# A change to a kernel

A Trainium2 kernel in raw Bass. Each change is traced through the code before it is run; then its result is given, and at the end why.

## The inputs

From the reference program:

~~~python
D_MODEL = 1024
BATCH = 1
SEQ = 256
DEPTH = 2
CHUNK = 64
N_MIXERS = 2
N_CONV_LAYERS = (DEPTH + 1) // 2
N_MLA_LAYERS = DEPTH // 2
CONV_WIDTH = 31
MLA_HEADS = 8
MLA_NOPE = 128
MLA_ROPE = 64
MLA_V = 128
MLA_Q_RANK = 384
MLA_KV_RANK = 256
ROPE_THETA = 10000.0
Q_BLOCK = 128
PEER_HEADS = 8
PEER_N_KEYS = 128
PEER_N_EXPERTS = PEER_N_KEYS * PEER_N_KEYS
PEER_D_QUERY = 256
PEER_TOPK = 16
PEER_TOKEN_BLOCK = 128
LN_EPS = 1e-5
RMS_EPS = 1e-6
DEEPNORM_ALPHA = (2 * DEPTH) ** 0.25
DEEPNORM_BETA = (8 * DEPTH) ** -0.25
kernel_name = 'hybrid_conv_mla_peer_deepnorm'
_drawn_inputs = setup_inputs
def setup_inputs(seed: int = 0) -> dict:
    key = jax.random.key(seed)
    ks = jax.random.split(key, 32)
    f32 = jnp.float32
    D, L, Lc, Lm = D_MODEL, DEPTH, N_CONV_LAYERS, N_MLA_LAYERS
    nrm = lambda k, shape, s: jax.random.normal(k, shape, f32) * s
    gain = lambda k, shape: 1.0 + 0.02 * jax.random.normal(k, shape, f32)
    x = jax.random.normal(ks[0], (BATCH, SEQ, D), f32)
    offsets = jax.random.randint(ks[1], (BATCH, 1), 0, 4096, dtype=jnp.int32)
    positions = offsets + jnp.arange(SEQ, dtype=jnp.int32)[None, :]
    return {
        'x': x,
        'positions': positions,
        'conv_w_in': nrm(ks[2], (Lc, D, 2 * D), D ** -0.5),
        'conv_b_in': nrm(ks[3], (Lc, 2 * D), 0.02),
        'conv_w_dw': nrm(ks[4], (Lc, CONV_WIDTH, D), CONV_WIDTH ** -0.5),
        'conv_b_dw': nrm(ks[5], (Lc, D), 0.02),
        'conv_ln_g': gain(ks[6], (Lc, D)),
        'conv_ln_b': nrm(ks[7], (Lc, D), 0.02),
        'conv_w_out': nrm(ks[8], (Lc, D, D), D ** -0.5 * DEEPNORM_BETA),
        'conv_b_out': nrm(ks[9], (Lc, D), 0.02),
        'mla_w_in': nrm(ks[10], (Lm, D, MLA_Q_RANK + MLA_KV_RANK + MLA_ROPE), D ** -0.5),
        'mla_q_norm': gain(ks[11], (Lm, MLA_Q_RANK)),
        'mla_kv_norm': gain(ks[12], (Lm, MLA_KV_RANK)),
        'mla_w_uq': nrm(ks[13], (Lm, MLA_Q_RANK, MLA_HEADS * (MLA_NOPE + MLA_ROPE)), MLA_Q_RANK ** -0.5),
        'mla_w_uk': nrm(ks[14], (Lm, MLA_KV_RANK, MLA_HEADS * MLA_NOPE), MLA_KV_RANK ** -0.5),
        'mla_w_uv': nrm(ks[15], (Lm, MLA_KV_RANK, MLA_HEADS * MLA_V), MLA_KV_RANK ** -0.5 * DEEPNORM_BETA),
        'mla_w_out': nrm(ks[16], (Lm, MLA_HEADS * MLA_V, D), (MLA_HEADS * MLA_V) ** -0.5 * DEEPNORM_BETA),
        'peer_w_q': nrm(ks[17], (L, D, PEER_HEADS * PEER_D_QUERY), D ** -0.5),
        'peer_sub_keys': nrm(ks[18], (L, 2, PEER_N_KEYS, PEER_D_QUERY // 2), (PEER_D_QUERY // 2) ** -0.5),
        'peer_u': nrm(ks[19], (L, PEER_N_EXPERTS, D), D ** -0.5),
        'peer_v': nrm(ks[20], (L, PEER_N_EXPERTS, D), DEEPNORM_BETA),
        'ln1_g': gain(ks[21], (L, D)),
        'ln1_b': nrm(ks[22], (L, D), 0.02),
        'ln2_g': gain(ks[23], (L, D)),
        'ln2_b': nrm(ks[24], (L, D), 0.02),
    }
def setup_inputs(seed=0):
    import zlib
    import numpy as np
    out = dict(_drawn_inputs(seed))
    spreads = {}
    factors = {'mla_q_norm': 8.0, 'mla_kv_norm': 8.0}
    for name, (base, spread) in spreads.items():
        noise = np.random.default_rng([zlib.crc32(name.encode()), seed]).standard_normal(out[name].shape)
        drawn = base * np.exp(spread * noise) if base else spread * noise
        out[name] = __import__('jax').numpy.asarray(drawn.astype(out[name].dtype))
    for name, factor in factors.items():
        out[name] = (out[name] * factor).astype(out[name].dtype)
    return out
~~~

## The kernel

This version passes the check below. Parts that the changes do not touch are left out, as marked.

~~~python
from contextlib import ExitStack
import concourse.bass as bass
from concourse import mybir
F32 = mybir.dt.float32
F32R = mybir.dt.float32r
F16 = mybir.dt.float16
I32 = mybir.dt.int32
U32 = mybir.dt.uint32
ACT = mybir.ActivationFunctionType
ALU = mybir.AluOpType
AX = mybir.AxisListType
P = 128
D = 1024
T = 256
HALVES = T // P
KD = D // P
DEPTH = 2
# ... lines 18 to 20 left out
TAPS = 31
# ... lines 22 to 35 left out
PER_GROUP = KD // GROUPS
# ... lines 37 to 43 left out
PH = 8
NKEYS = 128
TOPK = 16
# ... lines 47 to 64 stand in the diff
OUT_EARLY = (12, 15, 19)
# ... lines 66 to 73 stand in the diff
_g = 0
for _name, _n in STREAM:
# ... lines 76 to 79 left out
PROJECTED = {"wq0": KD}
# ... lines 81 to 83 left out
PARTS = 2
PART = KD // PARTS
# ... lines 86 to 88 left out
C_BIN, C_BDW, C_LNG, C_LNB, C_TAPS = 0, 2 * KD, 3 * KD, 4 * KD, 5 * KD
CONV_COLS = 5 * KD + KD * TAPS
M_FREQ = KQ + KKV
MLA_COLS = KQ + KKV + 1
# ... lines 93 to 99 stand in the diff
for _n, _room in enumerate((91, 99, 107, 44, 52)):
    far("conv_out", RING + _n, _room)
for _n, _room in enumerate((64, 75, 83, 0)):
    far("wq0", _n, _room)
U_FAR, U_FAR_FROM = (40, 48, 56), 9
for _layer in range(DEPTH):
    for _i in range(U_FAR_FROM, EARLY):
        _k = (_i - U_FAR_FROM) % (len(U_FAR) + RING)
# ... lines 108 to 121 stand in the diff
    far("wq1", _n, _room)
OUT_LOWS_POOL = [FIRST["conv_out"] + _n for _n in (1, 2, 3, 4, 5, 7)]
USED_BEFORE = {}
# ... lines 125 to 131 stand in the diff
    n = c - FIRST["v0"] if c < FIRST["mla_in"] else c - FIRST["v1"]
    return min(_g - 1, c + RING + max(0, n - GROW_FROM + 1) // GROW_EVERY)
# ... lines 134 to 140 stand in the diff
    first = bank_of(EARLY + 2 * pair)
    return slice(first, first + 2)
# ... lines 143 to 149 stand in the diff
        def sem(name):
            return ctx.enter_context(nc.semaphore(name))
# ... lines 152 to 158 stand in the diff
        xT_high, xT_low = xT[:, :, 0, :], xT[:, :, 1, :]
        cross = sb("cross", [P, 2, T])
        x = sb("x", [P, HALVES, D])
        aux = sb("aux", [P, 3 * D])
        ident = sb("ident", [P, P])
        ones = sb("ones", [P, P])
        index2 = sb("index2", [P, BATCHES, 2, BATCH, 2], F16)
        gate2 = sb("gate2", [P, BATCHES, 2, BATCH, 2], F16)
        iota16 = sb("iota16", [P, P], F16)
# ... lines 168 to 178 stand in the diff
        value_gate = room(52, KD * T).rearrange("p (k t) -> p k t", k=KD)
        padded = room(14, KD * ROW).rearrange("p (k t) -> p k t", k=KD)
        conv = room(24, KD * T).rearrange("p (k t) -> p k t", k=KD)
        rows_n = room(32, HALVES * D).rearrange("p (h n) -> p h n", h=HALVES)
# ... lines 183 to 198 left out
        gate_scaled = room(90, T)
# ... lines 200 to 208 left out
        chosen = aux[:, 16 * P:16 * P + 3 * T].rearrange("p (q t) -> p q t", q=3)
# ... lines 210 to 228 left out
        att_st = room(72, 64)
        uq_w = room(74, 12 * KQ * P).rearrange("p (j k c) -> p j k c", k=KQ, c=P)
# ... lines 231 to 239 stand in the diff
        first_landed = sem("first_half_block_landed")
        second_landed = sem("second_half_block_landed")
# ... lines 242 to 249 left out
        ln_in = [sem(f"ln_rows_in_{n}") for n in range(2 * DEPTH)]
# ... lines 251 to 255 left out
        a_high = sem("a_high_made")
        a_low = sem("a_low_made")
# ... lines 258 to 283 left out
        chosen_ok = sem("experts_chosen")
# ... lines 285 to 287 left out
        cross_ok = sem("cross_products_copied")
        sum_ok = sem("cross_products_added")
# ... lines 290 to 318 left out
        att_t = sem("attention_transposed")
        att_c = sem("attention_probsT")
# ... lines 321 to 326 stand in the diff
        def high_at(c):
            if c in FAR:
                return far_homes[:, FAR[c]:FAR[c] + 4, :].rearrange("p b t -> p (b t)")
# ... lines 330 to 334 left out
        def group_bank(h, g):
            bank = ((work[:, 0, :], y[:, 2, :], work[:, 1, :], y[:, 3, :]),
                    (work[:, 2, :], work[:, 0, :], work[:, 3, :], work[:, 1, :]))[h][g]
            return bank[:, 0:PER_GROUP * P].rearrange("p (k t) -> p k t", t=P)
        def row_bank(h, k):
            at = k % PART * P
# ... lines 341 to 343 left out
        def row_group(h, g):
            if g == GROUPS - 1:
                return y[:, 0, PER_GROUP * h * P:PER_GROUP * (h + 1) * P]
            at = PER_GROUP * g % PART * P
            return work[:, 2 * h + PER_GROUP * g // PART, at:at + PER_GROUP * P]
        def tap(k, w):
            at = C_TAPS + k * TAPS + w
            return conv_p[:, at:at + 1]
        def spread_gates(b):
            q = b % 2
# ... lines 354 to 364 stand in the diff
                sp.dma_start(raw[:, slot, :], src[c - FIRST[name]]).then_inc(landed[slot], 16)
            for part in range(X_PARTS):
                ks = slice(X_PART * part, X_PART * (part + 1))
                sp.dma_start(xT_in[:, ks, :], x_cols[:, ks, :]).then_inc(xT_in_ok[part], 16)
                if part < 2:
                    cols = slice(part * D // 2, (part + 1) * D // 2)
                    sp.dma_start(raw[:, 0, cols], blocks["conv_in"][0][:, cols]).then_inc(
                        (first_landed, landed[0])[part], 16)
            sp.wait_ge(first_landed, 16)
            for part, ready in ((0, second_landed), (1, landed[1])):
                cols = slice(part * D // 2, (part + 1) * D // 2)
                sp.dma_start(raw[:, 1, cols], blocks["conv_in"][1][:, cols]).then_inc(ready, 16)
            sp.wait_ge(landed[0], 16)
            load("conv_in", 2)
            sp.wait_ge(xT_in_ok[X_PARTS - 1], 16)
            sp.dma_start(conv_p, conv_par).then_inc(conv_par_in, 16)
# ... lines 381 to 388 stand in the diff
            for part in range(PARTS):
                cols = slice(part * D // PARTS, (part + 1) * D // PARTS)
                sp.wait_ge(x_ready[1], PARTS * (2 * DEPTH - 1) + part + 1)
# ... lines 392 to 398 stand in the diff
        @block.gpsimd
        def _(pool):
# ... lines 401 to 405 left out
            nc.gpsimd.memset(ident[:], 0.0).then_inc(pool_fill, 1)
# ... lines 407 to 413 left out
            pool.wait_ge(high_made, 1)
            nc.gpsimd.tensor_tensor(low[:, 0, right], raw[:, 0, right], high[:, 0, right].bitcast(F32),
                                    ALU.subtract).then_inc(low_made[0], 1)
            low_stage(3, FIRST["conv_out"] + 1)
            for w in range(2, TAPS):
# ... lines 419 to 422 left out
                nc.gpsimd.tensor_tensor(total, products[:, w - 2, :] if w < 4 else total, product,
                                        ALU.add).then_inc(pool_step, 1)
            pool.wait_ge(pool_step, TAPS - 2)
            nc.gpsimd.tensor_tensor(conv[:, POOL_CHUNK, :], pool_sums[:, 0, :], pool_sums[:, 1, :],
                                    ALU.add).then_inc(pool_conv, 1)
            for c in OUT_LOWS_POOL:
# ... lines 429 to 435 stand in the diff
                    nc.gpsimd.memset(k_masked, 0.0).then_inc(consts, 1)
# ... lines 437 to 439 left out
                    low_stage(FIRST["mla_out"] + RING, FIRST["wq1"] + LEAD["wq1"])
# ... lines 441 to 447 stand in the diff
                for c in (c0, c0 + 1):
                    wait_low(c)
# ... lines 450 to 471 stand in the diff
                        pe.wait_ge(emptied, c - BANKS + 1 - first + PROJECTED[name])
                elif name == "conv_in":
                    out_ = work[:, c % BANKS, 0:T]
                    if c >= BANKS:
                        chunk, gate = divmod(c - BANKS, 2)
                        pe.wait_ge(emptied if gate else glu_ok, chunk + 1)
                else:
                    out_ = work[:, c % RING, 0:T]
                    full = first + LEAD.get(name, 0)
                    if c >= full + RING:
                        pe.wait_ge(emptied, c - RING + 1 - full + PROJECTED[name])
                w_high, w_low = high_at(c), low_at(c)
                for k in range(KD):
# ... lines 485 to 490 left out
                    elif c in (0, 1) and k == PART:
# ... lines 492 to 498 stand in the diff
                        mm.then_inc(xT_free, 1)
                mm.then_inc(block_used, 1)
            def project_wide(name, c):
                full = FIRST[name] + LEAD[name]
                wait_low(c)
                if c >= full + RING:
                    pe.wait_ge(emptied, c - RING + 1 - full + PROJECTED[name])
                both = work[:, c % RING, :].rearrange("p (s t) -> p s t", s=2)
                w_high, w_low = high_at(c), low_at(c)
                for k in range(KD):
                    cols = slice(k * P, (k + 1) * P)
                    nc.tensor.matmul(both, w_high[:, cols], xT[:, k], start=(k == 0), stop=False)
                for k in range(KD):
                    cols = slice(k * P, (k + 1) * P)
                    mm = nc.tensor.matmul(both[:, 0, :], w_low[:, cols], xT_high[:, k, :],
                                          start=False, stop=(k == KD - 1))
                mm.then_inc(block_used, 1)
            def project(name, lo=0, hi=None, splits=None):
                first = FIRST[name]
                for c in range(first + lo, first + (hi or BLOCKS[name])):
                    project_block(name, c, splits if c == first else None)
            def lead(name, norm, h, blocks, width, out_, turn=False):
                rows = slice(h * P, (h + 1) * P)
                for m in blocks:
# ... lines 523 to 525 left out
                    w_high, w_low = high_at(c), low_at(c)
                    for n_in in range(D // width):
# ... lines 528 to 530 left out
                        cols = slice(n_in * width, (n_in + 1) * width)
# ... lines 532 to 535 left out
                    if h == HALVES - 1:
                        mm.then_inc(block_used, 1)
# ... lines 538 to 540 left out
            def turn_rows(dst, src, n):
                for j in range(n):
                    cols = slice(j * P, (j + 1) * P)
                    mm = nc.tensor.transpose(dst[:, cols], src[:, cols], ident[:])
                return mm
            def combine_block(a_slot, c, start, stop, halves=range(HALVES), sides=range(2)):
                w_high, w_low = high_at(c), low_at(c)
                for h in halves:
                    rows = slice(h * P, (h + 1) * P)
# ... lines 550 to 554 left out
                if HALVES - 1 in halves and 1 in sides:
# ... lines 556 to 561 stand in the diff
                    mm = part(n, (1,), (0,))
                mm.then_inc(y_left, 1)
                for i, n in enumerate(blocks):
# ... lines 565 to 567 left out
            def combine_tail(first, norm, wait_block, whole, wait_half=None):
                def part(n, halves, sides=range(2)):
                    return combine_block(n, first + n, whole and n == 0, n == TAIL - 1, halves, sides)
                for n in range(TAIL):
                    wait_block(first + n)
                    mm = part(n, (0,))
                mm.then_inc(y_half, 1)
                combine_second_half(part, norm, range(TAIL), TURN_AFTER[min(norm, 1)], wait_half)
# ... lines 576 to 645 left out
            for layer in range(DEPTH):
# ... lines 647 to 747 left out
                wq, norm = f"wq{layer}", 2 * layer
# ... lines 749 to 778 left out
                def spread(b):
                    before = batches_before(layer)
                    pe.wait_ge(hots_ok, before + b + 1)
                    if b >= 2:
                        pe.wait_ge(gated, before + b - 1)
                        pe.wait_ge(placed, before + b - 1)
                    q = b % 2
                    for t in range(BATCH):
                        cols = slice(t % 4 * NKEYS, (t % 4 + 1) * NKEYS)
# ... lines 788 to 794 left out
                for pair in range(PAIRS):
                    project_merged(layer, pair)
                    if pair in BATCH_OF:
                        spread(BATCH_OF[pair])
# ... lines 799 to 804 stand in the diff
                    wait_low(c)
                    pe.wait_ge(a_low, c + 1 - first + NKEYS * layer)
                for c in range(first, end_of[v] - TAIL):
                    wait_both(c)
                    combine_block((c - first) % KD, c, c == first, False)
                combine_tail(end_of[v] - TAIL, 2 * layer + 1, wait_both, False)
        @block.scalar
        def _(act):
            A = nc.scalar.activation
            def load_table(function, n):
                A(warm[:, n:n + 1], ones[:, 0:1], function)
            rounded = [0]
# ... lines 817 to 824 stand in the diff
            def highs_to(c):
                for n in range(rounded[0], c + 1):
                    make_high(n)
            def project(name, empty, first=0):
                g0 = FIRST[name]
                for c in range(g0 + first, end_of[name]):
                    act.wait_ge(block_used, c + 1)
                    highs_to(c + RING)
                    empty(c - g0, work[:, c % RING, 0:T])
            def ln_rows(n, rows=None):
                for r in rows or range(LN_ROWS[n]):
                    act.dma_start(aux[:, r * D:(r + 1) * D],
                                  ln_par[n, r:r + 1, :].to_broadcast([P, D])).then_inc(ln_in[n], 16)
            def std(n, h):
# ... lines 839 to 841 left out
                A(stats[:, 30 + h:31 + h], stats[:, 28 + h:29 + h], ACT.Sqrt).then_inc(std_ok, 1)
            def split_xT(n, h):
                for part in range(PARTS):
                    act.wait_ge(x_turned, PARTS * (HALVES * n + h) + part + 1)
                    A(xT_high[:, PART * part:PART * (part + 1), h * P:(h + 1) * P],
                      work[:, 2 * h + part, :].rearrange("p (k t) -> p k t", t=P),
                      ACT.Copy).then_inc(xT_hi_ok, 1)
# ... lines 849 to 942 left out
            for layer in range(DEPTH):
                if layer == 1:
# ... lines 945 to 975 left out
                    def exps(h):
                        act.wait_ge(att_m, h + 1)
                        for q in range(HALVES):
                            cols = slice(q * P, q * P + (q + 1) * P)
                            n = 4 * (h % 2) + q
                            mm = A(probs[:, h % 2, cols], probs[:, h % 2, cols], ACT.Exp,
                                   bias=att_st[:, n:n + 1], scale=SCALE,
                                   accum_out=att_st[:, 8 + n:9 + n])
# ... lines 984 to 1005 left out
                wq = f"wq{layer}"
                full = FIRST[wq] + LEAD[wq]
                norm_and_split(2 * layer, full + RING - 1)
                for h in range(HALVES):
                    if h == 0:
                        act.wait_ge(lead_mm, (1, 4)[layer])
                    else:
                        act.wait_ge(block_used, full)
                    A(lead_rows[:, h, :], y[:, 2 * h, :], ACT.Copy).then_inc(lead_copied, 1)
                for h in range(HALVES):
                    act.wait_ge(lead_turned, HALVES * layer + h + 1)
                    A(queryT[:, 0:LEAD[wq], h * P:(h + 1) * P],
                      y[:, 2 * h + 1, :].rearrange("p (j t) -> p j t", t=P), ACT.Copy).then_inc(lead_ok, 1)
                    if h == 0:
                        act.wait_ge(block_used, full + 1)
                        highs_to(full + RING)
                for c in range(full, end_of[wq]):
                    n = c - full
                    act.wait_ge(block_used, c + 1)
                    if n >= 2:
                        act.wait_ge(emptied, PROJECTED[wq] + n - 1)
                    A(cross[:, n % 2, :], work[:, c % RING, T:2 * T], ACT.Copy).then_inc(query_cross_ok, 1)
                    highs_to(c + RING)
                u0 = FIRST[f"u{layer}"]
                act.wait_ge(block_used, u0 + 1)
                make_high(u0 + RING)
                for n in range(HALVES * HP // 4):
                    act.wait_ge(score_mm, 8 * layer + n + 1)
# ... lines 1034 to 1055 stand in the diff
                        A(cand_v, cand_v, ACT.Exp).then_inc(expo_ok, 1)
                    gelu(n)
                    if n + 1 < EARLY:
                        act.wait_ge(block_used, u0 + n + 2)
                        highs_to(u0 + last_high_u(n + 1))
                act.wait_ge(chosen_ok, layer + 1)
                split_after(u0 + EARLY)
# ... lines 1063 to 1069 stand in the diff
                    act.wait_ge(block_used, n + 2)
                    copy_cross(pair)
                    if pair + 1 == PAIRS:
# ... lines 1073 to 1076 left out
                    if pair in BATCH_OF:
                        place(BATCH_OF[pair])
                    gelu_pair(pair)
                    if pair + 1 < PAIRS:
# ... lines 1081 to 1096 stand in the diff
                    for dst, src in ((pos_i, positions.to_broadcast([P, T])), (mla_p[:], mla_par)):
                        act.dma_start(dst, src).then_inc(mla_par_in, 16)
                act.wait_ge(emptied, PROJECTED[f"u{layer}"] + NKEYS)
                end = end_of[f"v{layer}"]
                for c in range(v0, end - TAIL):
                    if layer == 0 and c == v0 + TRIG_AT:
                        act.wait_ge(ang_ok, 1)
# ... lines 1104 to 1109 stand in the diff
                    a_hi(c + RING)
                    if c == end - TAIL - 1:
# ... lines 1112 to 1123 left out
        def _(dve):
            V = nc.vector
            count = [0]
            def step(ins):
                count[0] += 1
                ins.then_inc(v_step, 1)
                dve.wait_ge(v_step, count[0])
# ... lines 1131 to 1138 left out
            def layer_norm(n, h, end, bias_in=False, left=False):
                xs, ys = x[:, h, :], y[:, 2 * h:2 * h + 2, :].rearrange("p b n -> p (b n)")
                sides = [slice(m * D // 2, (m + 1) * D // 2) for m in range(2)]
                def add(cols):
# ... lines 1143 to 1273 left out
            def make_onehots(layer, b):
                q, before = b % 2, batches_before(layer)
                if b >= 2:
                    dve.wait_ge(spread_ok, before + b - 1)
# ... lines 1278 to 1291 left out
            def gate(layer, b):
                before = batches_before(layer)
# ... lines 1294 to 1330 stand in the diff
                    make_onehots(layer, b)
                    scale_onehots(layer, b)
                    low_stage(u0 + EARLY + b + 1, u0 + EARLY + b + 2)
                low_stage(u0 + EARLY + 3, u0 + EARLY + 4)
                for pair in range(PAIRS):
# ... lines 1336 to 1340 left out
                    make_low(dve, V, u0 + n + 4)
                    if b is not None:
                        gate(layer, b)
# ... lines 1344 to 1356 stand in the diff
                for n in range(1, RING):
                    a_lo(layer, n)
# ... lines 1359 to 1365 stand in the diff
                    if c == end - TAIL - 1:
                        for n in range(NKEYS - TAIL + RING, NKEYS):
                            a_lo(layer, n)
                    low_stage(done, last_high(c) + 1)
                    done = last_high(c) + 1
                low_stage(done, end)
                done = max(done, end)
# ... lines 1373 to 1642 left out
def kernel(x, positions, conv_w_in, conv_b_in, conv_w_dw, conv_b_dw, conv_ln_g, conv_ln_b,
# ... lines 1644 to 1649 left out
    arr = {k: np.asarray(v) for k, v in dict(
        x=x, positions=positions, conv_w_in=conv_w_in, conv_b_in=conv_b_in, conv_w_dw=conv_w_dw,
        conv_b_dw=conv_b_dw, conv_ln_g=conv_ln_g, conv_ln_b=conv_ln_b, conv_w_out=conv_w_out,
        conv_b_out=conv_b_out, mla_w_in=mla_w_in, mla_q_norm=mla_q_norm, mla_kv_norm=mla_kv_norm,
        mla_w_uq=mla_w_uq, mla_w_uk=mla_w_uk, mla_w_uv=mla_w_uv, mla_w_out=mla_w_out,
        peer_w_q=peer_w_q, peer_sub_keys=peer_sub_keys, peer_u=peer_u, peer_v=peer_v,
# ... lines 1656 to 1659 left out
    def moving(w):
        n = w.shape[1]
        rows = w.reshape(KD, P, n).transpose(1, 0, 2).reshape(P, KD * n // D, D)
# ... lines 1663 to 1700 left out
    ins = {
# ... lines 1702 to 1705 left out
        "diag": diag.reshape(P, len(PE_CHUNKS), TAPS * P),
        "mla_par": mla_par,
# ... lines 1708 to 1713 stand in the diff
        "mla_out": arr["mla_w_out"][0].reshape(KD, P, D),
        "wq": np.stack([queries_in(arr["peer_w_q"][n]) for n in range(DEPTH)]),
        "u": arr["peer_u"].reshape(DEPTH, experts // P, P, KD, P).transpose(0, 1, 4, 3, 2)
# ... lines 1717 to 1729 left out
~~~

## The check

Each version is built for the chip and then run in the instruction-level simulator with its race detector on. The run must end, and the outputs must be finite and agree with the reference within bounds. A version can fail by a data race, a semaphore race, a deadlock, NaN or inf, wrong values, a read of memory that it has not written, or a refusal by the build. The simulator fills memory that was never written with NaN and refuses most reads of bytes that still belong to an earlier tile.

## Change 1, to the kernel above

~~~diff
--- before.py
+++ after.py
@@ -47,18 +47,28 @@
 HP = 2 * PH
 LOWEST = -3.0e38
 RING = 3
+RAW = 3
 BANKS = 4
-EARLY = 35
+EARLY = 39
 PAIRS = (NKEYS - 1 - EARLY) // 2
-CHOSEN_AT = 33
-EXP_AT = 24
-PICK_LOWS = (27, 33)
+CHOSEN_AT = 37
+EXP_AT = 28
+PICK_LOWS = (31, 37)
 TALL, WIDE = 4, 4
 CANDS = TALL * TOPK + (TOPK - TALL) * WIDE
 BATCH = 8
-BATCHES = T // BATCH
+SIDE = 32
+DT = T - SIDE
+SIDE_AT = P - SIDE
+SIDE_GROUPS = P // SIDE
+SIDE_ROWS = PH * TOPK // SIDE_GROUPS
+SIDE_BUFS = 3
+SIDE_DOTS_AT = {2 + _d * 7 // 4: _d for _d in range(SIDE_ROWS)}
+SIDE_GELU_AT = 58
+SIDE_SUMS_AT = {60 + _d * 7 // 4: _d for _d in range(SIDE_ROWS)}
+BATCHES = DT // BATCH
 DENSE = 8
-PAIR_OF = [_b if _b < DENSE else DENSE + (_b - DENSE) * 3 // 2 for _b in range(BATCHES)]
+PAIR_OF = [_b if _b < DENSE else DENSE + (_b - DENSE) * 7 // 4 for _b in range(BATCHES)]
 BATCH_OF = {_pair: _b for _b, _pair in enumerate(PAIR_OF)}
 GATE_SCALE = 2.0 ** 15
 assert EARLY + 2 * PAIRS == NKEYS - 1 and PAIR_OF[-1] < PAIRS
@@ -66,8 +76,8 @@
 OUT_HIGHS = (3, 4, 5, 6, 7, 8, 8, 8)
 OUT_LAG, OUT_WHOLE, OUT_TURN = 2, 2, 3
 ANGLES_AT = (16, 24, 32, 40)
-TRIG_AT = 56
-WEIGHTS_AT = (94, 100, 106)
+TRIG_AT = 64
+WEIGHTS_AT = (107, 111, 115)
 STREAM = [("conv_in", 2 * KD), ("conv_out", KD), ("wq0", HP), ("u0", NKEYS), ("v0", NKEYS),
           ("mla_in", KQ + KKV + 1), ("mla_out", KD), ("wq1", HP), ("u1", NKEYS), ("v1", NKEYS)]
 FIRST, BLOCKS = {}, {}
@@ -93,7 +103,7 @@
 LN_ROWS = [3, 2, 2, 2]
 TAIL = 8
 TURN_AFTER = (4, 2)
-GROW_FROM, GROW_EVERY = 63, 8
+GROW_FROM, GROW_EVERY = 71, 8
 FAR = {}
 def far(name, n, slot):
     FAR[FIRST[name] + n] = slot
@@ -108,14 +118,11 @@
         if _k < len(U_FAR):
             far(f"u{_layer}", _i, U_FAR[_k])
 V_FAR = (0, 8, 16, 24, 32, 40, 48, 56)
-V_FAR_LATE = 64
 for _layer in range(DEPTH):
     for _i in range(GROW_FROM, NKEYS + (LEAD["mla_in"] if _layer == 0 else 0)):
-        _k = (_i - GROW_FROM) % (len(V_FAR) + RING + 1)
+        _k = (_i - GROW_FROM) % (len(V_FAR) + RING)
         if _k < len(V_FAR):
             far(f"v{_layer}", _i, V_FAR[_k])
-        elif _k == len(V_FAR) + RING:
-            far(f"v{_layer}", _i, V_FAR_LATE)
 for _n, _room in enumerate((74, 82, 90, 12, 100)):
     far("mla_out", RING + _n, _room)
 for _n, _room in enumerate((112, 120, 0, 20)):
@@ -125,7 +132,7 @@
 _last = {}
 for _c in range(_g):
     _home = ("far", FAR[_c]) if _c in FAR else _c % RING
-    if _home in _last and (_c not in FAR or _last[_home] >= _c - 2 * (len(V_FAR) + RING + 1)):
+    if _home in _last and (_c not in FAR or _last[_home] >= _c - 2 * (len(V_FAR) + RING)):
         USED_BEFORE[_c] = _last[_home] + 1
     _last[_home] = _c
 def last_high(c):
@@ -134,7 +141,7 @@
 def last_high_u(n):
     if n < PICK_LOWS[0] - RING:
         return n + RING + min(n // 6, RING)
-    return n + RING + (2 if n < 26 else 1 if n < 31 else 0)
+    return n + RING + (2 if n < 30 else 1 if n < 35 else 0)
 def bank_of(n):
     return (n + RING) % BANKS
 def pair_banks(pair):
@@ -143,7 +150,7 @@
 def gated_tokens(pair):
     return BATCH * sum(p <= pair for p in PAIR_OF)
 def program(nc, x_rows, x_cols, positions, conv_par, diag, mla_par, ln_par, keys, w_uq, w_uk, w_uv,
-            blocks, out):
+            u_rows, blocks, out):
     with ExitStack() as ctx:
         def sb(name, shape, dtype=F32):
             return ctx.enter_context(nc.sbuf_tensor(name, shape, dtype))
@@ -152,7 +159,7 @@
         big_at = -(-nc.sbuf_base // 32) * 32
         big = sb("big", [P, NKEYS, T])
         far_homes = nc.alloc_sbuf_tensor_at("far_homes", [P, NKEYS, T], F32R, offset=big_at)
-        raw = sb("raw", [P, RING, D])
+        raw = sb("raw", [P, RAW, D])
         high = sb("high", [P, RING, D], F32R)
         low = sb("low", [P, RING, D], F32R)
         xT = sb("xT", [P, KD, 2, T], F32R)
@@ -168,11 +175,20 @@
         warm = sb("warm", [P, 4])
         stats = sb("stats", [P, 64])
         mla_p = sb("mla_p", [P, MLA_COLS])
+        picks = sb("picks", [P, 2, SIDE_ROWS])
+        side_hid = sb("side_hid", [P, SIDE_ROWS])
         work = ctx.enter_context(nc.psum_tensor("work", [P, 4, 512], F32))
         y = ctx.enter_context(nc.psum_tensor("y", [P, 4, 512], F32))
         def room(slot, width, dtype=None):
             flat = big[:].rearrange("p b t -> p (b t)")[:, slot * T:slot * T + width]
             return flat if dtype is None else flat.bitcast(dtype)
+        hid = room(0, NKEYS * DT).rearrange("p (b t) -> p b t", t=DT)
+        side_x = room(112, D)
+        side_sum = side_x
+        side_rows = [room(116 + 4 * n, D) for n in range(SIDE_BUFS)]
+        own_picks = room(127, 2 * P).rearrange("p (s k) -> p s k", s=2)
+        pick_ids = picks[:, 0, :].bitcast(I32)
+        selector = cross[:, 0, 0:P]
         iota = room(126, P)
         xT_in = room(0, KD * T).rearrange("p (k t) -> p k t", k=KD)
         conv_p = room(8, CONV_COLS)
@@ -231,9 +247,9 @@
         uk_w = room(92, HEADS * KKV * P).rearrange("p (j k c) -> p j k c", k=KKV, c=P)
         uv_w = room(100, KKV * D).rearrange("p (k n) -> p k n", n=D)
         k_masked = room(108, 2 * T).rearrange("p (q t) -> p q t", q=2)
-        landed = [sem(f"block_landed_{s}") for s in range(RING)]
+        landed = [sem(f"block_landed_{s}") for s in range(RAW)]
         high_made = sem("high_made")
-        low_made = [sem(f"low_made_{s}") for s in range(RING)]
+        low_made = [sem(f"low_made_{s}") for s in range(RAW)]
         block_used = sem("block_used")
         emptied = sem("emptied")
         xT_in_ok = [sem(f"xT_input_in_{part}") for part in range(X_PARTS)]
@@ -321,6 +337,14 @@
         att_o = sem("attention_out")
         att_h = sem("attention_out_high")
         att_l = sem("attention_out_low")
+        own_picked = sem("side_choice_copied")
+        picks_in = sem("side_choice_in")
+        side_x_in = sem("side_tokens_in")
+        side_in = [sem(f"side_rows_in_{n}") for n in range(SIDE_BUFS)]
+        side_used = sem("side_rows_used")
+        side_gelu = sem("side_hidden_made")
+        selector_ok = sem("selector_made")
+        side_zero = sem("side_columns_cleared")
         out_ok = sem("output_stored")
         def batches_before(layer):
             return layer * BATCHES
@@ -354,11 +378,12 @@
             return y[:, 2 * q:2 * q + 2, :].rearrange("p u n -> p (u n)").rearrange(
                 "p (t e) -> p e t", e=NKEYS)
         end_of = {name: FIRST[name] + BLOCKS[name] for name in FIRST}
+        v_rows = blocks["v"].rearrange("l b p n -> (l b p) n")
         block = ctx.enter_context(nc.Block())
         @block.sync
         def _(sp):
             def load(name, c):
-                slot = c % RING
+                slot = c % RAW
                 src = blocks[name[:-1] if name[-1] in "01" else name]
                 if name[-1] in "01":
                     src = src[int(name[-1])]
@@ -381,8 +406,9 @@
             sp.wait_ge(first_low, 1)
             for name, _ in STREAM:
                 for c in range(max(FIRST[name], RING), end_of[name]):
-                    sp.wait_ge(high_made, c - RING + 1)
-                    sp.wait_ge(low_made[c % RING], c // RING)
+                    if c >= RAW:
+                        sp.wait_ge(high_made, c - RAW + 1)
+                        sp.wait_ge(low_made[c % RAW], c // RAW)
                     load(name, c)
             sp.wait_ge(x_ready[0], 2 * DEPTH)
             sp.dma_start(out[0], x[:, 0, :]).then_inc(out_ok, 16)
@@ -392,7 +418,7 @@
                 sp.dma_start(out[1][:, cols], x[:, 1, cols]).then_inc(out_ok, 16)
             sp.wait_ge(out_ok, 16 * (1 + PARTS))
         def make_low(eng, ops, c):
-            slot = c % RING
+            slot = c % RAW
             eng.wait_ge(high_made, c + 1)
             ops.tensor_tensor(low_at(c), raw[:, slot, :], high_at(c).bitcast(F32),
                               ALU.subtract).then_inc(low_made[slot], 1)
@@ -429,7 +455,30 @@
                 make_low(pool, nc.gpsimd, c)
             for layer in range(DEPTH):
                 u0 = FIRST[f"u{layer}"]
+                pool.wait_ge(block_used, end_of[f"wq{layer}"])
+                nc.gpsimd.memset(xT[:, :, :, DT:T].bitcast(F32), 0.0).then_inc(side_zero, 1)
                 low_stage(u0 + RING, u0 + PICK_LOWS[0])
+                pool.wait_ge(own_picked, layer + 1)
+                for g in range(SIDE_GROUPS):
+                    at = slice(SIDE * g, SIDE * (g + 1))
+                    nc.gpsimd.dma_start(picks[at], own_picks[SIDE_AT:P, :, SIDE_ROWS * g:SIDE_ROWS * (g + 1)]
+                                        ).then_inc(picks_in, 16)
+                    nc.gpsimd.dma_start(side_x[at], x[SIDE_AT:P, 1, :]).then_inc(side_x_in, 16)
+                for pair in range(PAIRS - 2):
+                    make_low(pool, nc.gpsimd, u0 + EARLY + 2 * pair + 5)
+                pool.wait_ge(picks_in, 16 * SIDE_GROUPS * (layer + 1))
+                def gather(n):
+                    before = 2 * SIDE_ROWS * layer + n
+                    if before >= SIDE_BUFS:
+                        pool.wait_ge(side_used, before - SIDE_BUFS + 1)
+                    rows, at = (u_rows, n) if n < SIDE_ROWS else (v_rows, n - SIDE_ROWS)
+                    nc.gpsimd.indirect_dma_start(
+                        out=side_rows[before % SIDE_BUFS], out_offset=None, in_=rows,
+                        in_offset=bass.IndirectOffsetOnAxis(ap=pick_ids[:, at:at + 1], axis=0),
+                        element_offset=layer * NKEYS * NKEYS * D
+                    ).then_inc(side_in[before % SIDE_BUFS], 16)
+                for n in range(2 * SIDE_ROWS):
+                    gather(n)
                 if layer == 0:
                     pool.wait_ge(block_used, end_of["mla_in"])
                     nc.gpsimd.memset(mask, 0.0).then_inc(pool_fill, 1)
@@ -441,7 +490,7 @@
         @block.tensor
         def _(pe):
             def wait_low(c):
-                pe.wait_ge(low_made[c % RING], c // RING + 1)
+                pe.wait_ge(low_made[c % RAW], c // RAW + 1)
             def project_merged(layer, pair):
                 first = FIRST[f"u{layer}"]
                 c0 = first + EARLY + 2 * pair
@@ -450,22 +499,23 @@
                     if c == c0:
                         pe.wait_ge(emptied, PROJECTED[f"u{layer}"] + c - first - 2)
                     bank = bank_of(c - first)
-                    both = work[:, bank, :].rearrange("p (s t) -> p s t", s=2)
+                    both = work[:, bank, 0:2 * DT].rearrange("p (s t) -> p s t", s=2)
                     w_high, w_low = high_at(c), low_at(c)
                     for k in range(KD):
                         cols = slice(k * P, (k + 1) * P)
-                        nc.tensor.matmul(both, w_high[:, cols], xT[:, k], start=(k == 0), stop=False)
+                        nc.tensor.matmul(both, w_high[:, cols], xT[:, k, :, 0:DT], start=(k == 0), stop=False)
                     for k in range(KD):
                         cols = slice(k * P, (k + 1) * P)
-                        mm = nc.tensor.matmul(both[:, 0, :], w_low[:, cols], xT_high[:, k, :],
+                        mm = nc.tensor.matmul(both[:, 0, :], w_low[:, cols], xT_high[:, k, 0:DT],
                                               start=False, stop=(k == KD - 1))
                     mm.then_inc(block_used, 1)
             def project_block(name, c, splits=None, release=False):
                 first = FIRST[name]
+                tokens = DT if name[0] == "u" else T
                 if c > 1:
                     wait_low(c)
                 if name[0] == "u":
-                    out_ = work[:, bank_of(c - first), 0:T]
+                    out_ = work[:, bank_of(c - first), 0:DT]
                     if c == first + NKEYS - 1:
                         pe.wait_ge(emptied, PROJECTED[name] + c - first - 2)
                     elif c >= first + BANKS:
@@ -492,7 +542,7 @@
                         wait_low(c)
                     cols = slice(k * P, (k + 1) * P)
                     for n, (w, m) in enumerate(((w_high, xT_high), (w_high, xT_low), (w_low, xT_high))):
-                        mm = nc.tensor.matmul(out_, w[:, cols], m[:, k, :],
+                        mm = nc.tensor.matmul(out_, w[:, cols], m[:, k, 0:tokens],
                                               start=(k == 0 and n == 0),
                                               stop=(k == KD - 1 and n == 2))
                     if release and k == RING - 1:
@@ -556,6 +606,12 @@
                     mm.then_inc(block_used, 1)
                 return mm
             def combine_second_half(part, norm, blocks, turn_after, wait_block=None):
+                if norm % 2 == 1:
+                    pe.wait_ge(selector_ok, norm // 2 + 1)
+                    pe.wait_ge(side_used, 2 * SIDE_ROWS * (norm // 2 + 1))
+                    for m in range(2):
+                        nc.tensor.matmul(y[:, 2 + m, :], selector, side_sum[:, m * 512:(m + 1) * 512],
+                                         start=False, stop=False)
                 for n in blocks:
                     if wait_block is not None:
                         wait_block(n)
@@ -799,6 +855,7 @@
                 project_block(f"u{layer}", FIRST[f"u{layer}"] + NKEYS - 1, release=True)
                 pe.wait_ge(gated, batches_before(layer + 1))
                 pe.wait_ge(placed, batches_before(layer + 1))
+                pe.wait_ge(side_zero, layer + 1)
                 v = f"v{layer}"
                 first = FIRST[v]
                 def wait_both(c):
@@ -817,8 +874,8 @@
             def make_high(c):
                 assert c == rounded[0]
                 rounded[0] += 1
-                slot = c % RING
-                act.wait_ge(landed[slot], 16 * (c // RING + 1))
+                slot = c % RAW
+                act.wait_ge(landed[slot], 16 * (c // RAW + 1))
                 if c in USED_BEFORE:
                     act.wait_ge(block_used, USED_BEFORE[c])
                 A(high_at(c), raw[:, slot, :], ACT.Copy).then_inc(high_made, 1)
@@ -1034,22 +1091,22 @@
                     A(scores[:, 4 * n:4 * n + 4, :].rearrange("p j n -> p (j n)"), y[:, n % 4, :],
                       ACT.Copy).then_inc(score_ok, 1)
                 def gelu(n):
-                    A(big[:, n, :], work[:, bank_of(n), 0:T], ACT.Gelu).then_inc(emptied, 1)
+                    A(hid[:, n, :], work[:, bank_of(n), 0:DT], ACT.Gelu).then_inc(emptied, 1)
                 def gelu_pair(pair):
                     n, here = EARLY + 2 * pair, gated_tokens(pair)
                     banks = work[:, pair_banks(pair)]
                     act.wait_ge(sum_ok, PAIRS * layer + pair + 1)
-                    if here < T:
-                        A(big[:, n:n + 2, here:T], banks[:, :, here:T], ACT.Gelu)
+                    if here < DT:
+                        A(hid[:, n:n + 2, here:DT], banks[:, :, here:DT], ACT.Gelu)
                     A(banks[:, :, 0:here], banks[:, :, 0:here], ACT.Gelu).then_inc(late_ok, 1)
                 def copy_cross(pair):
-                    A(cross[:], work[:, pair_banks(pair), T:2 * T], ACT.Copy).then_inc(cross_ok, 1)
+                    A(cross[:, :, 0:DT], work[:, pair_banks(pair), DT:2 * DT], ACT.Copy).then_inc(cross_ok, 1)
                 def split_after(c):
                     act.wait_ge(block_used, c + 1)
                     make_high(c + RING)
                 v0 = FIRST[f"v{layer}"]
                 def a_hi(c):
-                    A(xT_high[:, (c - v0) % KD, :], big[:, c - v0, :], ACT.Copy).then_inc(a_high, 1)
+                    A(xT_high[:, (c - v0) % KD, 0:DT], hid[:, c - v0, :], ACT.Copy).then_inc(a_high, 1)
                 for n in range(EARLY):
                     if n == EXP_AT:
                         act.wait_ge(expo_in, layer + 1)
@@ -1063,7 +1120,7 @@
                 def place(b):
                     done = EARLY + 2 * PAIR_OF[b]
                     act.wait_ge(spread_ok, batches_before(layer) + b + 1)
-                    A(big[:, done:, b * BATCH:(b + 1) * BATCH], spread_gates(b)[:, done:, :],
+                    A(hid[:, done:, b * BATCH:(b + 1) * BATCH], spread_gates(b)[:, done:, :],
                       ACT.Copy, scale=1.0 / GATE_SCALE).then_inc(placed, 1)
                 for pair in range(PAIRS):
                     n = u0 + EARLY + 2 * pair
@@ -1081,16 +1138,16 @@
                         split_after(n + 2)
                 def mla_weights(n):
                     js = slice(4 * n, 4 * n + 4)
-                    act.wait_ge(a_low, 74 + 18)
+                    act.wait_ge(a_low, 106)
                     act.dma_start(uq_w[:, js], w_uq[:, js]).then_inc(w_uq_in, 16)
                 def key_weights():
-                    act.wait_ge(a_low, 100 + 8)
+                    act.wait_ge(a_low, 124)
                     act.dma_start(uk_w, w_uk).then_inc(w_ukv_in, 16)
                     act.dma_start(uv_w, w_uv).then_inc(w_ukv_in, 16)
                 for c in range(v0 + 1, v0 + RING):
                     a_hi(c)
                 split_after(u0 + NKEYS - 1)
-                last = work[:, bank_of(NKEYS - 1), 0:T]
+                last = work[:, bank_of(NKEYS - 1), 0:DT]
                 A(last, last, ACT.Gelu).then_inc(late_ok, 1)
                 ln_rows(2 * layer + 1)
                 if layer == 0:
@@ -1104,6 +1161,9 @@
                         A(sinT[0:P // 2], angle[0:P // 2], ACT.Sin)
                         A(sinT[P // 2:P], angle[P // 2:P], ACT.Sin, scale=-1.0)
                         A(cosT, turns, ACT.Sin).then_inc(trig_ok, 1)
+                    if c == v0 + SIDE_GELU_AT:
+                        act.wait_ge(side_used, SIDE_ROWS * (2 * layer + 1))
+                        A(side_hid[:], side_hid[:], ACT.Gelu).then_inc(side_gelu, 1)
                     if layer == 0 and c - v0 in WEIGHTS_AT:
                         mla_weights(WEIGHTS_AT.index(c - v0))
                     act.wait_ge(block_used, c + 1)
@@ -1294,37 +1354,42 @@
                 done = EARLY + 2 * PAIR_OF[b]
                 dve.wait_ge(placed, before + b + 1)
                 dve.wait_ge(emptied, PROJECTED[f"u{layer}"] + done)
-                hid = big[:, 0:done, b * BATCH:(b + 1) * BATCH]
-                V.scalar_tensor_tensor(hid, spread_gates(b)[:, 0:done, :], 1.0 / GATE_SCALE, hid,
+                here = hid[:, 0:done, b * BATCH:(b + 1) * BATCH]
+                V.scalar_tensor_tensor(here, spread_gates(b)[:, 0:done, :], 1.0 / GATE_SCALE, here,
                                        ALU.mult, ALU.mult).then_inc(gated, 1)
             def add_cross(layer, pair):
                 dve.wait_ge(cross_ok, PAIRS * layer + pair + 1)
-                sums = work[:, pair_banks(pair), 0:T]
-                V.tensor_tensor(sums, sums, cross[:], ALU.add).then_inc(sum_ok, 1)
+                sums = work[:, pair_banks(pair), 0:DT]
+                V.tensor_tensor(sums, sums, cross[:, :, 0:DT], ALU.add).then_inc(sum_ok, 1)
             def late(layer, pair):
                 n, here = EARLY + 2 * pair, gated_tokens(pair)
                 dve.wait_ge(late_ok, (PAIRS + 1) * layer + pair + 1)
                 dve.wait_ge(placed, batches_before(layer) + here // BATCH)
-                V.tensor_tensor(big[:, n:n + 2, 0:here], work[:, pair_banks(pair), 0:here],
-                                big[:, n:n + 2, 0:here], ALU.mult).then_inc(emptied, 2)
+                V.tensor_tensor(hid[:, n:n + 2, 0:here], work[:, pair_banks(pair), 0:here],
+                                hid[:, n:n + 2, 0:here], ALU.mult).then_inc(emptied, 2)
             def late_last(layer):
                 n = NKEYS - 1
                 dve.wait_ge(late_ok, (PAIRS + 1) * (layer + 1))
                 dve.wait_ge(placed, batches_before(layer + 1))
-                V.tensor_tensor(big[:, n, :], work[:, bank_of(n), 0:T], big[:, n, :],
+                V.tensor_tensor(hid[:, n, :], work[:, bank_of(n), 0:DT], hid[:, n, :],
                                 ALU.mult).then_inc(emptied, 1)
             def gate_blocks(layer):
                 u0 = FIRST[f"u{layer}"]
+                dve.wait_ge(chosen_ok, layer + 1)
+                mine = slice(SIDE_AT, P)
+                V.scalar_tensor_tensor(own_picks[mine, 0, :].bitcast(I32), chosen[mine, 0, P:T], float(NKEYS),
+                                       chosen[mine, 1, P:T], ALU.mult, ALU.add)
+                V.tensor_copy(own_picks[mine, 1, :], chosen[mine, 2, P:T]).then_inc(own_picked, 1)
                 low_stage(u0 + PICK_LOWS[1], u0 + CHOSEN_AT + 3)
                 dve.wait_ge(chosen_mm, layer + 1)
                 twice = [P, BATCHES, BATCH, 2]
                 def by_batch(ap):
                     return ap.rearrange("p (b t) -> p b t", t=BATCH).unsqueeze(3).to_broadcast(twice)
-                step(V.tensor_scalar(gate_scaled, y[:, 1, 0:T], GATE_SCALE, None, ALU.mult))
-                V.tensor_copy(gate2[:, :, 1], by_batch(gate_scaled))
+                step(V.tensor_scalar(gate_scaled[:, 0:DT], y[:, 1, 0:DT], GATE_SCALE, None, ALU.mult))
+                V.tensor_copy(gate2[:, :, 1], by_batch(gate_scaled[:, 0:DT]))
                 for s in range(2):
-                    step(V.tensor_copy(index2[:, :, s], by_batch(y[:, 0, s * T:(s + 1) * T])))
-                step(V.tensor_tensor(gate2[:, :, 0], by_batch(gate_scaled), gate2[:, :, 1],
+                    step(V.tensor_copy(index2[:, :, s], by_batch(y[:, 0, s * T:s * T + DT])))
+                step(V.tensor_tensor(gate2[:, :, 0], by_batch(gate_scaled[:, 0:DT]), gate2[:, :, 1],
                                      ALU.subtract))
                 low_stage(u0 + CHOSEN_AT + 3, u0 + EARLY + 1)
                 for b in range(2):
@@ -1344,13 +1409,13 @@
                     late(layer, pair)
                     if more:
                         make_onehots(layer, b + 2)
-                    if pair + 1 < PAIRS:
+                    if pair == PAIRS - 2:
                         make_low(dve, V, u0 + n + 5)
                     if more:
                         scale_onehots(layer, b + 2)
             def a_lo(layer, n):
                 dve.wait_ge(a_high, n + NKEYS * layer + 1)
-                V.tensor_tensor(xT_low[:, n % KD, :], big[:, n, :], xT_high[:, n % KD, :].bitcast(F32),
+                V.tensor_tensor(xT_low[:, n % KD, 0:DT], hid[:, n, :], xT_high[:, n % KD, 0:DT].bitcast(F32),
                                 ALU.subtract).then_inc(a_low, 1)
             def combine(layer):
                 v0, end = FIRST[f"v{layer}"], end_of[f"v{layer}"]
@@ -1359,7 +1424,39 @@
                 make_low(dve, V, v0 + RING - 1)
                 late_last(layer)
                 done = v0 + RING
+                before = 2 * SIDE_ROWS * layer
+                step(V.memset(selector, 0.0))
+                for g in range(SIDE_GROUPS):
+                    at = slice(SIDE * g, SIDE * (g + 1))
+                    last = V.tensor_copy(selector[at, SIDE_AT:P], ident[at, at])
+                last.then_inc(selector_ok, 1)
+                def rows_of(n):
+                    dve.wait_ge(side_in[n % SIDE_BUFS], 16 * (n // SIDE_BUFS + 1))
+                    return side_rows[n % SIDE_BUFS]
+                def side_dot(d):
+                    rows = rows_of(before + d)
+                    if d == 0:
+                        dve.wait_ge(side_x_in, 16 * SIDE_GROUPS * (layer + 1))
+                    V.scalar_tensor_tensor(rows, rows, 1.0, side_x, ALU.mult, ALU.mult,
+                                           accum_out=side_hid[:, d:d + 1]).then_inc(side_used, 1)
+                def side_weighted(d):
+                    n = before + SIDE_ROWS + d
+                    weight = side_hid[:, d:d + 1]
+                    if d == 0:
+                        dve.wait_ge(side_gelu, layer + 1)
+                        step(V.tensor_tensor(side_hid[:], side_hid[:], picks[:, 1, :], ALU.mult))
+                    rows = rows_of(n)
+                    dve.wait_ge(side_used, n)
+                    if d == 0:
+                        V.tensor_scalar(side_sum, rows, weight, None, ALU.mult).then_inc(side_used, 1)
+                    else:
+                        V.scalar_tensor_tensor(side_sum, rows, weight, side_sum, ALU.mult,
+                                               ALU.add).then_inc(side_used, 1)
                 for c in range(v0, end - TAIL):
+                    if c - v0 in SIDE_DOTS_AT:
+                        side_dot(SIDE_DOTS_AT[c - v0])
+                    if c - v0 in SIDE_SUMS_AT:
+                        side_weighted(SIDE_SUMS_AT[c - v0])
                     if layer == 0 and c - v0 + RING in ANGLES_AT:
                         angles(ANGLES_AT.index(c - v0 + RING))
                     a_lo(layer, c - v0 + RING)
@@ -1708,6 +1805,7 @@
         "ln_par": ln_par,
         "keys": arr["peer_sub_keys"].transpose(0, 3, 1, 2),
         "w_uq": w_uq, "w_uk": w_uk, "w_uv": w_uv,
+        "u_rows": arr["peer_u"].reshape(DEPTH * NKEYS * NKEYS, D),
         "conv_in": conv_in,
         "conv_out": arr["conv_w_out"][0].reshape(KD, P, D),
         "mla_in": mla_in,
~~~

### Trace

**1. Hunks in diff order.**
- Constants: EARLY 35 to 39, with CHOSEN_AT, EXP_AT and PICK_LOWS up by 4. SIDE=32, DT=224, BATCHES=28, SIDE_ROWS=32, SIDE_BUFS=3, and a new PAIR_OF slope.
- TRIG_AT, WEIGHTS_AT and GROW_FROM move. V_FAR_LATE goes, so the V cycle is 11.
- Buffers: `picks`, `side_hid`; views `hid`, `side_x`, `side_rows`, `own_picks`, `selector`.
- RAW (3) replaces RING for raw slots. New semaphores are added.
- Pool: clears xT columns 224..255, distributes picks and x, takes over lows, gathers rows.
- PE: u uses 224 columns; two selector matmuls join odd norms.
- ACT: `hid`, new a_low waits, the side Gelu.
- DVE: ids, the selector, side dots and sums. Host: `u_rows`.

**2. Space and overlays.** index2 and gate2 each go from 2048 to 28·2·8·2·2 = 1792 bytes, saving 512. `picks` adds 256 and `side_hid` 128, so the total falls. `hid` takes 128·224 = 28672 floats, exactly slots 0..111. side_x is 112..115 and the row buffers are 116..119, 120..123 and 124..127. `own_picks` in slot 127 lies inside buffer 2. Could gather 2 overwrite it early? `pool.wait_ge(picks_in, 16 * SIDE_GROUPS * (layer + 1))` comes before every gather, and 64 increments mean all four copies have landed.

**3. Early far homes.** U_FAR blocks run i=9..38, five cycles of six. At n+1=27 ACT may make high 33, whose home was last used by 27. The wait is `block_used, u0 + n + 2` = u0+28, so block 27 is finished. At n+1=34 it makes 38, whose ring residue last held 32. At 36 it makes 39, after 36 is used. Slot 40 starts at float 10240, hid block 45, which early GELU (up to 38) does not reach. `place(0)` reaches it only after PE has passed pair 0.

**4. V homes against `hid`.** The last home starts at slot 56. If its low occupies the next four slots (`low_at` is left out), it ends at float 16384, block 73. Block 78 is the first with that home and is made at c=75. ACT has then waited for block 75, which PE multiplied after a_low 76. Blocks 64..73 have been read. At the largest growth, +6, a ring home can repeat after 9: c+9 needs block c, which `block_used, c + 1` gives.

**5. MLA weights.** uq_w starts at 74·256=18944 and ends at 23552; 23552/224=105.1, so block 105 must be consumed and 106 is the right count. uk/uv end at 27648, inside block 123, so 124 is right. At c=v0+107 ACT has issued a_hi through 109, so 106 is reachable. Does 124 deadlock? a_hi through the loop to c=119 gives 122. The call of `key_weights` and the tail a_hi calls are in left-out lines 1112-1123. This order is unseen and gives no finding.

**6. Low production.** PAIRS=44. Pool makes u0+44+2·pair for pairs 0..41, hence 44..126; DVE makes 43+2·pair, and at pair 42 also 128; then 129 at pair 43 and 130 in combine. All are covered once. Two engines increment one low_made slot: can c+3 arrive before c? SP loads c+3 only after `low_made[c % RAW]` reaches (c+3)//3, which includes c. Landing, high and low c+3 follow. Ordered, so no wait can be met by the wrong increment. At RAW=3 `if c >= RAW` changes nothing.

**7. Cleared columns.** Pool waits `block_used, end_of[wq]`, after the last full-width reader; u reads 0:DT only. a_hi and a_lo write 0:DT only, so v sees zeros in the side tokens. PE waits `side_zero, layer + 1` before v. The next split_xT follows PE's turn, hence the memset.

**8. Narrow PSUM layout.** `both` spans 448 columns in one bank, 2×224, and the moving operand has the same shape. copy_cross reads DT:2·DT and add_cross adds cross[:, :, 0:DT]. late uses `here` up to 224: PAIR_OF[27]=8+33=41<44. Shapes agree. The last block uses 0:DT throughout.

**9. Choice.** DVE waits chosen_ok, then forms first·128+second as int32 on partitions 96..127. Both inputs start in quadrant 3. own_picked is on the second instruction; the Trainium skill's TensorE page states that VectorE is strict FIFO, so the first write precedes it. The meaning of chosen's planes and columns P:T (half 1) is fixed in left-out lines. The transposed use, two indices in y bank 0 and the gate in bank 1, agrees with planes 0, 1, 2. own_picks and picks move as raw bytes, read back through `bitcast(I32)`.

**10. Pool copies and gathers.** picks[32g..] gets columns 32g..32g+31 of tokens 224..255, one expert per partition and column. side_x holds the matching x rows, read before layer_norm rewrites them since DVE waits `side_x_in` 64 in side_dot(0). Gather 0..2 do not wait. Gather 3 waits side_used≥1 and reuses buffer 0; gather 63 waits 61. Layer 1 starts at 64, buffer 1, waiting 62. DVE's rows_of uses the same n%3 with 16·(n//3+1). Each buffer has one DMA in flight, as the DMA page demands for shared semaphores. element_offset layer·16384·1024 matches both row tables.

**11. Dots and sums.** Dots are at c−v0=2..56, sums at 60..114, below 120. ACT's Gelu at 58 waits side_used 32 (layer 1: 96). DVE reaches 56 needing from ACT's loop a_high up to 59 and the highs up to v0+58 beforehand, which ACT makes by its trip 55, and dots run before that trip's a_lo, so ACT at 58 is not in a cycle. Later sums wait side_used n, namely every earlier one. picks' arrival reaches DVE through Pool's wait and side_in.

**12. Selector matmul.** cross's last reader is add_cross on DVE itself. memset is stepped, then four 32×32 identity copies; column 96+p%32 collects four groups into rows 96..127. PE waits selector_ok and side_used 64·(layer+1). Banks y[:,2] and y[:,3] were started at c==first and the tail uses start=False, so these add. Operands are both F32, 512 columns, one bank each. The norm test selects 1 and 3 only. The next ACT write of cross follows PE's y_left.

**13. Remaining binding.** `u_rows` is inserted before `blocks` in both the signature and `ins`. The call is left out.

**14. Weighing.** No printed line yields a fault. The riskiest access is the gather into slot 124..127 over own_picks, closed by the picks_in wait; next is key_weights' 124, which rests on unseen order. The forecast is a pass.

Verdict before the run: it passes the check (chance of passing: 75 in 100).

### Result

The version passed the check. It also gave the right result on a Trainium2 chip.

## Why change 1 passed

A near version failed with a data race:

~~~text
RaceCondition: Serialization hazard (Pool instruction with Q7 core 2 reading SBUF partitions 32-47 then Pool instruction with Q7 core 0 reading SBUF partitions 32-47): the earlier instruction completes at semaphore $205 >= 16 and engine Pool has only waited for $205 >= 0 when the current instruction issues; two Q7 cores both reading, or both writing, the same 16 SBUF partitions at the same time can corrupt data and hang the Pool engine (seen on trn2 hardware). Make the Pool engine wait for the earlier instruction's completion before it issues the current one.
Earlier instruction:
[cut]
~~~

From that version to this one:

~~~diff
--- before.py
+++ after.py
@@ -344,5 +344,4 @@
         side_used = sem("side_rows_used")
         side_gelu = sem("side_hidden_made")
-        side_fill = sem("selector_cleared")
         selector_ok = sem("selector_made")
         side_zero = sem("side_columns_cleared")
@@ -479,14 +478,5 @@
                         element_offset=layer * NKEYS * NKEYS * D
                     ).then_inc(side_in[before % SIDE_BUFS], 16)
-                for n in range(SIDE_BUFS):
-                    gather(n)
-                pool.wait_ge(emptied, PROJECTED[f"u{layer}"] + NKEYS)
-                nc.gpsimd.memset(selector, 0.0).then_inc(side_fill, 1)
-                pool.wait_ge(side_fill, layer + 1)
-                for g in range(SIDE_GROUPS):
-                    at = slice(SIDE * g, SIDE * (g + 1))
-                    last = nc.gpsimd.tensor_copy(selector[at, SIDE_AT:P], ident[at, at])
-                last.then_inc(selector_ok, 1)
-                for n in range(SIDE_BUFS, 2 * SIDE_ROWS):
+                for n in range(2 * SIDE_ROWS):
                     gather(n)
                 if layer == 0:
@@ -1436,4 +1426,9 @@
                 done = v0 + RING
                 before = 2 * SIDE_ROWS * layer
+                step(V.memset(selector, 0.0))
+                for g in range(SIDE_GROUPS):
+                    at = slice(SIDE * g, SIDE * (g + 1))
+                    last = V.tensor_copy(selector[at, SIDE_AT:P], ident[at, at])
+                last.then_inc(selector_ok, 1)
                 def rows_of(n):
                     dve.wait_ge(side_in[n % SIDE_BUFS], 16 * (n // SIDE_BUFS + 1))
~~~

The weak place is Pool's neighbourhood around `gather(n)`. The near version placed, after three gathers, `nc.gpsimd.tensor_copy(selector[at, SIDE_AT:P], ident[at, at])`. For g=1 that copy starts at partition 32, so its Q7 core 0 reads 32-47.

An instruction counted from partition 0 gives those partitions to core 2. The message names cores, not lines. The earlier party is likely a first gather reading `pick_ids` over 128 partitions: it ends at 16 on its `side_in`, and Pool waited for none before the copies. `pool.wait_ge(emptied, ...)` and `pool.wait_ge(side_fill, layer + 1)` do not cover it.

The deciding rule is the message's: two Q7 cores may not both read, or both write, the same 16 partitions unordered. Here DVE makes the selector: `step(V.memset(selector, 0.0))`, four `V.tensor_copy`, then `last.then_inc(selector_ok, 1)`. Pool goes straight through `for n in range(2 * SIDE_ROWS):`. Of the compute it adds, the xT memset and the lows' `raw` operand are printed with all partitions, which gives one core map; `low_at` is left out.

The move is sound on DVE: `cross` was last read by DVE's own `add_cross`, whose `sum_ok` ACT waits for before the `late_ok` that DVE waits for ahead of the memset, and PE waits for `selector_ok`. The chip run also passed.

The trace in hindsight. The forecast was right. Step 12 came nearest: it followed the selector on DVE, from `memset is stepped` to PE's selector_ok wait. Step 10 closed the gathers' buffers and counts.

But no step compared Pool instructions' start partitions, the hazard the near version met, so the pass was reached without that check.

Steps 4, 5, 9 and 12 leaned on left-out lines: `low_at`, `key_weights`' call, chosen's planes, and what follows `y_left`. Step 9 also took FIFO order to show that the earlier DVE write had landed, which the page does not say. The pass shows that these points held in the runs made; it does not prove the FIFO inference.

To carry over. When compute with a shifted start partition is put on Pool beside a gather or full-height instruction, list which Q7 core touches each 16 partitions and check that Pool waits for the earlier completion. Moving that compute to VectorE removes this hazard but needs its own ordering with the buffer's earlier readers.
